# A change to a kernel

A Trainium2 kernel in raw Bass. Each change is traced through the code before it is run; then its result is given, and at the end why.

## The inputs

From the reference program:

~~~python
D_MODEL = 1024
BATCH = 1
SEQ = 1024
DEPTH = 2
N_EVEN = (DEPTH + 1) // 2
N_ODD = DEPTH // 2
HEAD_DIM = 64
ATTN_HEADS = D_MODEL // (2 * HEAD_DIM)
ATTN_KV_HEADS = max(1, ATTN_HEADS // 4)
WINDOW = 128
ATTN_BLOCK = 128
SSM_D_INNER = D_MODEL // 2
SSM_HEAD_DIM = 64
SSM_HEADS = SSM_D_INNER // SSM_HEAD_DIM
SSM_GROUPS = 2
SSM_D_STATE = 128
SSM_CONV = 4
SSM_CHUNK = 128
SSM_CONV_CH = SSM_D_INNER + 2 * SSM_GROUPS * SSM_D_STATE
Q_COLS = ATTN_HEADS * HEAD_DIM
KV_COLS = ATTN_KV_HEADS * HEAD_DIM
MIX_WIDTH = Q_COLS + SSM_D_INNER
IN_COLS = Q_COLS + 2 * KV_COLS + SSM_D_INNER + SSM_CONV_CH + SSM_HEADS
CONV_CH = D_MODEL
CONV_KERNEL = 31
MOE_GROUPS = 4
MOE_EXPERTS_PER_GROUP = 8
MOE_EXPERTS = MOE_GROUPS * MOE_EXPERTS_PER_GROUP
MOE_TOP_K = 2
EXPERT_FF = D_MODEL // 2
MOE_BLOCK = 128
RMS_EPS = 1e-6
LN_EPS = 1e-5
kernel_name = 'hybrid_swa_ssd_conformer_hmoe'
~~~

The reference program's inputs, by name, type and shape:

~~~text
x: float32 [1, 1024, 1024]
mix_norm_g: float32 [1, 1024]
w_in: float32 [1, 1024, 2312]
q_norm_g: float32 [1, 64]
k_norm_g: float32 [1, 64]
attn_sinks: float32 [1, 8]
ssm_conv_w: float32 [1, 4, 1024]
ssm_conv_b: float32 [1, 1024]
ssm_dt_bias: float32 [1, 8]
ssm_a_log: float32 [1, 8]
ssm_d: float32 [1, 8]
ssm_out_norm_g: float32 [1, 512]
w_out: float32 [1, 1024, 1024]
conv_norm_g: float32 [1, 1024]
conv_w_pw1: float32 [1, 1024, 2048]
conv_b_pw1: float32 [1, 2048]
conv_w_dw: float32 [1, 31, 1024]
conv_b_dw: float32 [1, 1024]
conv_ln_g: float32 [1, 1024]
conv_ln_b: float32 [1, 1024]
conv_w_pw2: float32 [1, 1024, 1024]
conv_b_pw2: float32 [1, 1024]
moe_norm_g: float32 [2, 1024]
moe_w_group: float32 [2, 1024, 4]
moe_b_group: float32 [2, 4]
moe_w_expert: float32 [2, 1024, 32]
moe_b_expert: float32 [2, 4, 8]
moe_w_gate_up: float32 [2, 32, 1024, 1024]
moe_w_down: float32 [2, 32, 512, 1024]
~~~

## The kernel

This version passes the check below. Parts that the changes do not touch are left out, as marked.

~~~python
from contextlib import ExitStack
import math
import numpy as np
import concourse.bass as bass
import concourse.mybir as mybir
from concourse.alu_op_type import AluOpType as ALU
F32 = mybir.dt.float32
I32 = mybir.dt.int32
BF16 = mybir.dt.bfloat16
ACT = mybir.ActivationFunctionType
AX = mybir.AxisListType
P = 128
D = 1024
T = 1024
NT = T // P
KD = D // P
# ... lines 17 to 29 left out
NE = NG * EG
# ... lines 31 to 37 left out
TB = 32
FIXED, FULL, LARGE = 2, 2, 14
# ... lines 40 to 42 left out
def capacities():
    n = NE - FIXED
    by_place = [3 * TB] * FIXED + [0] * n
    for nth in range(n):
        by_place[FIXED + place_of(nth)] = TB * (2 + (nth < FULL + LARGE) + (nth < FULL))
    return by_place
CAP = capacities()
class Link:
    def __init__(self, eng, sem, per=None):
        self.eng, self.sem, self.per, self.base, self.n = eng, sem, per, 0, 0
    def begin(self, turn):
        if self.per is not None and self.n:
            assert self.n == self.per, (self.n, self.per)
        self.base, self.n = turn * self.per, 0
    def __call__(self, ins):
        self.n += 1
        ins.then_inc(self.sem, 1)
        self.eng.wait_ge(self.sem, self.base + self.n)
# ... lines 61 to 82 left out
class Trunk:
    def __init__(self, nc, ins, out):
        self.nc, self.i, self.out = nc, ins, out
    def build(self):
        nc = self.nc
        with ExitStack() as ctx:
# ... lines 89 to 95 left out
            self.ps = ctx.enter_context(nc.psum_tensor("ps", [P, 8, 512], F32))
# ... lines 97 to 99 left out
            self.hbuf = nc.dram_tensor("h_rows", (T, D), F32).ap()
            self.ybuf = nc.dram_tensor("y_rows", (2 * T, D), F32).ap()
            self.dma_sems = [{n: ctx.enter_context(nc.semaphore(f"{n}_{layer}")) for n in (
                "table_made", "gathered0", "gathered1", "stored0", "stored1", "stored2", "stored3",
                "over_gathered", "over_stored")} for layer in range(2)]
# ... lines 105 to 115 left out
    I = k.i
# ... lines 117 to 123 left out
def mixer(k):
    nc, x, ident, upper, ones, mhalf, ps = k.nc, k.x, k.ident, k.upper, k.ones, k.mhalf, k.ps
    I = k.i
    G_IN, CONV_B, CONV_W, G_SSM, G_QK, ROWS = 0, 1, 2, 6, 7, 8
    with ExitStack() as ctx:
        sb = lambda name, shape, dt=F32: ctx.enter_context(nc.sbuf_tensor(name, shape, dt))
        sem = semaphores(nc, ctx)
# ... lines 131 to 208 left out
        dve_link, act_link, pool_link = sem("dve_link"), sem("act_link"), sem("pool_link")
# ... lines 210 to 236 left out
        def _(pool):
# ... lines 238 to 243 left out
            pool.affine_select(out=ident[:], in_=ident[:], compare_op=ALU.not_equal, fill=1.0, base=0,
                               pattern=[[-1, P]], channel_multiplier=1).then_inc(ident_ready, 1)
            pool.affine_select(out=upper[:], in_=upper[:], compare_op=ALU.is_ge, fill=0.0, base=0,
# ... lines 247 to 257 left out
            aff = dict(fill=NEG, base=0, pattern=[[-1, P]], channel_multiplier=1)
# ... lines 259 to 261 left out
            seen = dict(fill=NEG, base=0, pattern=[[1, P]], channel_multiplier=-1)
            pool.affine_select(out=mask[:, 1, 0:P], in_=mask[:, 1, 0:P], compare_op=ALU.is_gt, **seen).then_inc(consts, 1)
# ... lines 264 to 281 left out
            def dt_and_rows(c, p):
# ... lines 283 to 285 left out
                pool.tensor_tensor(ua[:], upper[:, :].unsqueeze(1).to_broadcast([P, NS, P]),
                                   a[:, :].unsqueeze(2).to_broadcast([P, NS, P]), ALU.mult).then_inc(ua_ready, 1)
# ... lines 288 to 293 left out
            def turn(c, p, nxt, nxt2, it):
                link.base, link.n = c * TURN_LINKS_POOL + first, 0
                pool.wait_ge(dec_ready, c + 1)
                pool.wait_ge(cb_out, c + 1)
                pool.tensor_tensor(mt[:, 0:4, :], dec[:, 0:4, :], cbm[:, 0:1, :].to_broadcast([P, 4, P]), ALU.mult).then_inc(mt_ready, 1)
                pool.tensor_tensor(mt[:, 4:8, :], dec[:, 4:8, :], cbm[:, 1:2, :].to_broadcast([P, 4, P]), ALU.mult).then_inc(mt_ready, 1)
                pool.wait_ge(xb_out, 2 * c + 2)
                pool.tensor_tensor(xde[:], xdt[:], se[:, 1, :].unsqueeze(2).to_broadcast([P, NS, DH]), ALU.mult).then_inc(xde_ready, 1)
# ... lines 302 to 321 left out
        def _(act):
# ... lines 323 to 408 left out
            def turn(c, p, nxt, nxt2, it):
                link.base, link.n = 2 * c + 2, 0
# ... lines 411 to 436 left out
        def _(dve):
            def normalise(c, p):
                dve.tensor_scalar(hn[:, :].unsqueeze(1), x[:, at(c), :], rstd[:, at(c)], None, ALU.mult).then_inc(hn_ready, 1)
            def hT_evacuate(c, p):
                dve.wait_ge(hn_turned, c + 1)
                for half in range(2):
                    dve.tensor_tensor(hT[:, 4 * half:4 * half + 4, :], ps[:, TR + half, :].rearrange("p (k t) -> p k t", k=4),
                                      par[:, 4 * half:4 * half + 4, G_IN:G_IN + 1].to_broadcast([P, 4, P]), ALU.mult).then_inc(hT_ready, 1)
            def qk_norm(c):
                dve.wait_ge(qk_squared, 2 * c + 2)
                dve.tensor_reduce(qk_ss[:, 0:NH], sq_q.rearrange("p (h d) -> p h d", d=DH), AX.X, ALU.add).then_inc(qk_summed, 1)
                dve.tensor_reduce(qk_ss[:, NH:NH + NKV], sq_k.rearrange("p (h d) -> p h d", d=DH), AX.X, ALU.add).then_inc(qk_summed, 1)
                dve.wait_ge(qk_rstd, c + 1)
                dve.tensor_tensor(qn[:].rearrange("p (h d) -> p h d", d=DH), q_raw[:].rearrange("p (h d) -> p h d", d=DH),
                                  qk_r[:, 0:8].unsqueeze(2).to_broadcast([P, NH, DH]), ALU.mult).then_inc(qk_normed, 1)
                for g in range(NKV):
                    ins = dve.tensor_scalar(kd[:, g, :, :], kvd[:, g * DH:(g + 1) * DH].unsqueeze(1).to_broadcast([P, 2, DH]),
# ... lines 454 to 471 left out
            link = Link(dve, dve_link)
# ... lines 473 to 475 left out
            turned = ps[:, S4, 0:KD * ROWS].rearrange("p (k n) -> p k n", k=KD)
            dve.tensor_copy(par[:, :, 0:G_QK], turned[:, :, 0:G_QK]).then_inc(par_ready, 1)
            dve.tensor_copy(par[:, 0:2, G_QK:ROWS], turned[:, 0:2, G_QK:ROWS]).then_inc(par_ready, 1)
# ... lines 479 to 489 left out
            def scores(c, p, g):
                dve.wait_ge(scored, 2 * c + g + 1)
                for b in range(2):
                    dve.tensor_tensor(s[:, g, 2 * b:2 * b + 2, :], ps[:, S4 + b, :].rearrange("p (j q) -> p j q", j=2),
                                      mask[:, p:p + 1, :].to_broadcast([P, 2, 2 * P]), ALU.add).then_inc(s_masked, 1)
                dve.wait_ge(s_masked, 4 * c + 2 * g + 2)
                dve.tensor_reduce(m[:, g, :], s[:, g, :, :], AX.X, ALU.max).then_inc(s_out, 1)
# ... lines 497 to 502 left out
            def yT_evacuate(c):
# ... lines 504 to 507 left out
                dve.tensor_tensor(yT[:, 4:8, :], ps[:, TR + 1, :].rearrange("p (k t) -> p k t", k=4),
                                  par[:, 4:8, G_SSM:G_SSM + 1].to_broadcast([P, 4, P]), ALU.mult).then_inc(yT_ready, 1)
# ... lines 510 to 514 left out
            def turn(c, p, nxt, nxt2, it):
                link.base, link.n = c * TURN + BEFORE, 0
# ... lines 517 to 527 left out
                dve.tensor_tensor(cbm[:], ps[:, B6, 0:256].rearrange("p (g l) -> p g l", g=2),
                                  upper[:, :].unsqueeze(1).to_broadcast([P, 2, P]), ALU.mult).then_inc(cb_out, 1)
# ... lines 530 to 532 left out
                link(dve.tensor_tensor(xskip[:].rearrange("p (h d) -> p h d", d=DH), xs, d_skip[:].unsqueeze(2).to_broadcast([P, NS, DH]), ALU.mult))
                dve.tensor_tensor(xdt[:], xs, dt[:, p, :].unsqueeze(2).to_broadcast([P, NS, DH]), ALU.mult).then_inc(xb_out, 1)
# ... lines 535 to 538 left out
                for g, bank in ((0, B7), (1, B6)):
                    rows = ps[:, bank, :].rearrange("p (h l) -> p h l", h=4)
                    dve.tensor_copy(sm[:, 2, 4 * g:4 * g + 4].unsqueeze(2), rows[:, :, P - 1:P]).then_inc(dve_link, 1)
# ... lines 542 to 545 left out
                dve.wait_ge(dve_link, link.base + link.n)
# ... lines 547 to 557 left out
                for g in range(2):
                    heads = lambda ap: ap.rearrange("p (j b d) -> p b j d", b=2, d=DH)
                    dve.tensor_tensor(heads(ycat[:, 256 * g:256 * g + 256]), heads(ps[:, S4, 256 * g:256 * g + 256]),
                                      rden[:, g, :].rearrange("p (b j) -> p b j", b=2).unsqueeze(3).to_broadcast([P, 2, 2, DH]),
                                      ALU.mult).then_inc(pv_out, 1)
                dve.wait_ge(y_done, c + 1)
                bc = lambda ap: ap.unsqueeze(2).to_broadcast([P, NS, DH])
# ... lines 565 to 739 left out
def moe(k, layer):
    nc, x, ident, upper, ones, mhalf, ps, I = k.nc, k.x, k.ident, k.upper, k.ones, k.mhalf, k.ps, k.i
    PAD = 1 << 16
    w_router, b_router, g_moe, gates = k.w_router[layer], k.b_router[layer], k.g_moe[layer], k.gates
    g_exp = k.g_exp[layer]
    blocks_of = [(q, tl) for q in range(NE) for tl in range(CAP[q] // TB)]
    first_of = [next(n for n, b in enumerate(blocks_of) if b[0] == q) for q in range(NE)]
    last_of = [first_of[q] + CAP[q] // TB - 1 for q in range(NE)]
    NB = len(blocks_of)
    NSORT = NE - FIXED
    with ExitStack() as ctx:
        sb = lambda name, shape, dt=F32: ctx.enter_context(nc.sbuf_tensor(f"{name}{layer}", shape, dt))
        sem = semaphores(nc, ctx, str(layer))
# ... lines 753 to 756 left out
        def early(shape):
            n = math.prod(shape[1:])
            b = 0 if used[0] + n <= KD * 2 * FF else 1
            flat = third[b][:, used[b]:used[b] + n]
            used[b] += n
            assert used[1] <= KF * D
            if len(shape) == 2:
                return flat
            names = "abc"[:len(shape) - 1]
            return flat.rearrange(f"p ({' '.join(names)}) -> p {' '.join(names)}", **dict(zip(names, shape[1:])))
# ... lines 767 to 769 left out
        hidx = sb("hidx", [P, NE], I32)
        yidx = sb("yidx", [P, P // TB, NE], I32)
        ss, rstd = sb("m_ss", [P, NT]), sb("m_rstd", [P, NT])
        h = early([P, 4, D])
        xT = sb("xT", [P, 2, KD, P])
        L = early([P, NT, NR])
        strict = early([P, P])
        desc = sb("desc", [P, NE])
        eid = sb("eid", [P, NE])
        pos_row = early([P, P])
# ... lines 780 to 783 left out
        slot_ids = sb("slot_ids", [P, 2, NT], I32)
        slot_next = sb("slot_next", [P, 2 * NT])
        pad = sb("pad", [P, MAX_OVER], I32)
        scan_mask = early([P, NE, NT + 1])
        gm, gw, wm = sb("gm", [P, NT]), sb("gw", [P, NT]), sb("wm", [P, NT])
        ge, go = sb("ge", [P, NT, NG]), sb("go", [P, NT, NG])
        E, W = early([P, NT, NE]), early([P, NT, NE])
        M = early([P, 2, NT, NE])
        M_flat = M[:, :, :, :].rearrange("p j i e -> p (j i) e")
        Msel = early([P, 2, NT, NE])
        Msel_flat = Msel[:, :, :, :].rearrange("p j i e -> p (j i) e")
        both = early([P, NE, NT + 1])
        top = [sb("top1_", [P, NT]), sb("top2_", [P, NT])]
        ex, den = sb("ex", [P, NT]), sb("m_den", [P, NT])
        pre = early([P, NE, NT + 1])
        rank = early([P, NE, NT])
        rank_sel, place_sel = early([P, 2 * NT]), early([P, 2 * NT])
        key = early([P, NE])
        cmp = early([P, NE, NE])
        nth = early([P, NSORT])
        up_to = early([P, NSORT])
        place = early([P, NE])
        V = early([P, 2 * NT, NE])
        R = early([P, 2 * NT, P])
# ... lines 808 to 813 stand in the diff
        cap_e, excess = early([P, NE]), early([P, NE])
        extra, incl, shift, oe = sb("extra", [P, NE]), sb("incl", [P, NE]), sb("shift", [P, NE]), sb("oe", [P, MAX_OVER])
        one_row = sb("one_row", [P, NE])
        pos, posf = sb("pos", [P, 2 * NT], I32), sb("posf", [P, 2 * NT])
        xg = sb("xg", [P, 2, D])
        sg = sb("sg", [P, 2, P])
        hh = sb("hh", [P, 2, P])
        hhT = sb("hhT", [P, 2, P])
        y = sb("my", [P, 4, D // 4])
        over_y = R[:, 0:NT, :].rearrange("p n t -> p (n t)")
        over_hh = R[:, NT:NT + KF, :]
        over_sg = R[:, NT + KF:2 * NT, :].rearrange("p n t -> p (n t)")
        over_slot = sb("over_slot", [P, 1], I32)
        over_h = sb("over_h", [P, 1])
        over_ih = sb("over_ih", [P, 1], I32)
        squared, rstd_ready, h_ready, x_turned, x_copied = sem("m_squared"), sem("m_rstd_ready"), sem("m_h_ready"), sem("m_turned"), sem("m_copied")
        h_stored = [sem(f"h_stored{n}_") for n in range(4)]
        scaled, routed, consts = sem("m_scaled"), sem("m_routed"), sem("m_consts")
# ... lines 832 to 837 stand in the diff
        wd_loaded = [sem(f"wd_loaded{p}_") for p in range(3)]
        zeroed = sem("zeroed")
        gathered = [k.dma_sems[layer][f"gathered{n}"] for n in range(2)]
        stored = [k.dma_sems[layer][f"stored{n}"] for n in range(4)]
        turned, xT_ready, gu_done, silu_ready, hh_ready = sem("e_turned"), sem("xT_ready"), sem("gu_done"), sem("silu_ready"), sem("hh_ready")
        hhT_ready, d_done, y_ready = sem("hhT_ready"), sem("d_done"), sem("e_y_ready")
        o_gathered, o_stored = k.dma_sems[layer]["over_gathered"], k.dma_sems[layer]["over_stored"]
        o_idx, o_index, o_turned, o_xT, o_gu, o_silu, o_hh, o_d, o_y, o_w = (sem(n) for n in (
            "o_idx", "o_index", "o_turned", "o_xT", "o_gu", "o_silu", "o_hh", "o_d", "o_y", "o_w"))
        waited, sp_waited = sem("e_waited"), sem("sp_waited")
        if layer == 1:
            y_loaded = [sem(f"y_loaded{i}_") for i in range(NT)]
            x_sum, out_done = sem("x_sum"), sem("out_done")
        w_gu = I["moe_w_gate_up"][layer].rearrange("e (p k) n -> e p k n", p=P)
        w_down = I["moe_w_down"][layer].rearrange("e (p k) n -> e p k n", p=P)
        y_quarters = k.ybuf.rearrange("t (g n) -> (t g) n", g=4)
        LOGITS, TABLE, RANKS, TOTALS, SPREAD = 4, 5, 6, 7, 0
        TRN, GU, Y = 0, 2, 6
        GATE, UP, DOWN = 2, 3, 4
        def load_gate_up(sp, e, p):
            sp.dma_start(wgu[:, p, :, :], w_gu[at(e)].rearrange("a p k n -> p (a k) n")).then_inc(gu_loaded[p], 16)
        def load_down(sp, e, p):
            sp.dma_start(wd[:, p, :, :], w_down[at(e)].rearrange("a p k n -> p (a k) n")).then_inc(wd_loaded[p], 16)
        def turns_over(eng, turn):
            n = eng.value_load(n_over[0:1, 0:1], min_val=0, max_val=MAX_OVER)
            with eng.If(n > 0):
                with eng.Fori(0, n) as j:
                    turn(j)
# ... lines 866 to 878 stand in the diff
                if q == 2:
                    sp.wait_ge(over_ready, 1)
                    for n in range(4):
                        sp.wait_ge(h_stored[n], 16 * NT // 4)
                else:
                    sp.wait_ge(gu_done, last_of[q - 3] + 1)
                load_gate_up(sp, e, q % 3)
# ... lines 886 to 891 stand in the diff
                sp.wait_ge(stored[n], 16 * len(range(n, NB, 4)))
            sp.wait_ge(table_made, 16 * 2 * NT)
            sp.wait_ge(over_ready, 1)
            def over(j):
                sp.dma_start(over_slot[:], k.token_slot[bass.ds(j * P, P), :]).then_inc(o_idx, 16)
                e = sp.value_load(over_expert[0:1, at(j)], min_val=0, max_val=NE - 1)
                sp.dma_start(wgu[:, 0, :, :], w_gu[at(e)].rearrange("a p k n -> p (a k) n")).then_inc(o_w, 16)
                sp.dma_start(wd[:, 0, :, :], w_down[at(e)].rearrange("a p k n -> p (a k) n")).then_inc(o_w, 16)
                sp.wait_ge(o_stored, j * 16 + 16)
                sp.sem_inc(sp_waited, 1)
            turns_over(sp, over)
            if layer == 1:
                for i in range(NT):
                    for j in range(2):
                        sp.dma_start(wgu[:, j, i, :], k.ybuf[j * T + i * P:j * T + (i + 1) * P, :]).then_inc(y_loaded[i], 16)
                for i in range(NT):
                    sp.wait_ge(x_sum, 2 * i + 2)
                    sp.dma_start(k.out[0, i * P:(i + 1) * P, :], x[:, i, :]).then_inc(out_done, 16)
                sp.wait_ge(out_done, 16 * NT)
        @block.scalar
        def _(act):
            junk = y[:, :, :].rearrange("p a n -> p (a n)")
            for i in range(NT):
# ... lines 915 to 918 left out
            for i in range(NT):
                if i >= 4:
                    act.wait_ge(h_stored[i % 4], 16 * (i // 4))
                act.activation(h[:, i % 4, :].rearrange("q (k p) -> q k p", k=KD), x[:, i, :].rearrange("q (p k) -> q k p", k=KD),
                               ACT.Copy, scale=rstd[:, i:i + 1]).then_inc(h_ready, 1)
                act.wait_ge(h_ready, i + 1)
# ... lines 925 to 951 left out
        def _(pool):
            link = Link(pool, pool_link)
            pool.memset(pad[:], PAD).then_inc(consts, 1)
            pool.memset(xg[:], 0.0).then_inc(zeroed, 1)
            pool.wait_ge(k.router_loaded, 16 * 6 * (layer + 1))
            pool.tensor_tensor(w_router[:, :, :], w_router[:, :, :], g_moe[:, :].unsqueeze(2).to_broadcast([P, KD, NR]), ALU.mult).then_inc(scaled, 1)
# ... lines 958 to 965 left out
            link(pool.affine_select(out=strict[:], in_=strict[:], compare_op=ALU.is_gt, fill=0.0, base=0,
                                    pattern=[[1, P]], channel_multiplier=-1))
            link(pool.iota(iota_i[:], [[1, P]], base=0, channel_multiplier=0))
            link(pool.iota(slot_ids[:], [[T, 2], [P, NT]], base=0, channel_multiplier=1))
            link(pool.tensor_copy(eid[:], iota_i[:, 0:NE]))
            link(pool.tensor_copy(place[:, 0:FIXED], iota_i[:, 0:FIXED]))
            link(pool.iota(iota_i[:], [[TB // 2, 2], [TB, P // TB], [1, TB // 2]], base=0, channel_multiplier=0))
            link(pool.tensor_copy(pos_row[:], iota_i[:]))
            link(pool.tensor_copy(slot_next[:], slot_ids[:].rearrange("p j i -> p (j i)")))
            link(pool.tensor_scalar(slot_next[:], slot_next[:], 1.0, None, ALU.add))
            link(pool.tensor_tensor(fold[:], ident[:, 0:NE], ident[:, NE:2 * NE], ALU.add))
            for g in range(2, P // NE):
                link(pool.tensor_tensor(fold[:], fold[:], ident[:, NE * g:NE * g + NE], ALU.add))
            link(pool.memset(quarter_f[:], 0.0))
            for g in range(1, 4):
                link(pool.affine_select(out=quarter_f[:, g:g + 1], in_=ones[:, 0:1], compare_op=ALU.is_ge, fill=0.0, base=-TB * g,
                                        pattern=[[0, 1]], channel_multiplier=1))
            link(pool.tensor_tensor(quarter[:], quarter_f[:, 1:2], quarter_f[:, 2:3], ALU.add))
            link(pool.tensor_tensor(quarter[:], quarter[:], quarter_f[:, 3:4], ALU.add))
            link(pool.tensor_scalar(quarter[:], quarter[:], 4.0, None, ALU.subtract))
            pool.tensor_scalar(desc[:], eid[:], -1.0, float(NE), ALU.mult, ALU.add).then_inc(consts, 1)
            last_h, last_y, last_slot = pool.to_reg(T - 1), pool.to_reg(8 * T - 1), pool.to_reg(MAX_OVER * P - 1)
            last_row = pool.to_reg(2 * T - 1)
            def gather(q):
                pool.indirect_dma_start(out=xg[:, q % 2, :], out_offset=None, in_=k.hbuf,
                                        in_offset=bass.IndirectOffsetOnAxis(ap=hidx[:, q:q + 1], axis=0),
                                        bounds_check=last_h, oob_is_err=False).then_inc(gathered[q % 2], 16)
            def scatter(n):
                q, tl = blocks_of[n]
                pool.wait_ge(y_ready, n + 1)
                pool.indirect_dma_start(out=y_quarters, out_offset=bass.IndirectOffsetOnAxis(ap=yidx[:, tl, q:q + 1], axis=0),
                                        in_=y[:, n % 4, :], in_offset=None, bounds_check=last_y,
                                        oob_is_err=False).then_inc(stored[n % 4], 16)
            def over_slots(n):
                pool.indirect_dma_start(out=k.token_slot, out_offset=bass.IndirectOffsetOnAxis(ap=pos[:, n:n + 1], axis=0),
                                        in_=slot_ids[:, n // NT, n % NT:n % NT + 1], in_offset=None, bounds_check=last_slot,
                                        oob_is_err=False).then_inc(table_made, 16)
            pool.wait_ge(zeroed, 1)
# ... lines 1004 to 1019 stand in the diff
                        pool.wait_ge(over_ready, 1)
                    over_slots(q - 4)
            def over(j):
                pool.wait_ge(o_index, j * 2 + 2)
                pool.sem_inc(waited, 1)
                pool.indirect_dma_start(out=xg[:, 0, :], out_offset=None, in_=k.hbuf,
                                        in_offset=bass.IndirectOffsetOnAxis(ap=over_ih[:, 0:1], axis=0),
                                        bounds_check=last_h, oob_is_err=False).then_inc(o_gathered, 16)
                pool.wait_ge(o_y, j * 2 + 2)
                pool.sem_inc(waited, 1)
                pool.indirect_dma_start(out=k.ybuf, out_offset=bass.IndirectOffsetOnAxis(ap=over_slot[:, 0:1], axis=0),
                                        in_=over_y, in_offset=None, bounds_check=last_row,
                                        oob_is_err=False).then_inc(o_stored, 16)
            turns_over(pool, over)
        @block.tensor
        def _(pe):
            def turn_x(i):
                if i >= 2:
                    pe.wait_ge(x_copied, 2 * i - 2)
                for j in range(KD):
                    mm = pe.transpose(ps[:, 2 * (i % 2) + j // 4, (j % 4) * P:(j % 4 + 1) * P], x[:, i, j * P:(j + 1) * P], ident[:])
                mm.then_inc(x_turned, 1)
            def route(i):
                pe.wait_ge(x_copied, 2 * i + 2)
                for j in range(KD):
                    mm = pe.matmul(ps[:, LOGITS, i * NR:(i + 1) * NR], xT[:, i % 2, j, :], w_router[:, j, :], start=(j == 0), stop=(j == KD - 1))
                mm.then_inc(routed, 1)
            for i in range(NT):
                turn_x(i)
                if i == 1:
                    pe.wait_ge(scaled, 1)
                if i:
                    route(i - 1)
            route(NT - 1)
            pe.wait_ge(both_ready, 1)
            pe.wait_ge(consts, 2)
            pe.matmul(ps[:, TOTALS, 0:NE * (NT + 1)], ones[:], both[:].rearrange("p e i -> p (e i)"), start=True, stop=True).then_inc(ranked, 1)
            pe.matmul(ps[:, RANKS, 0:NE * NT].rearrange("p (e i) -> p e i", i=NT), strict[:], both[:, :, 1:NT + 1], start=True, stop=True).then_inc(ranked, 1)
            for n in range(2 * NT):
                if n % NT == 0:
                    pe.wait_ge(rows_ready, n // NT + 1)
                g = n % 4
# ... lines 1062 to 1071 stand in the diff
                    columns = ps[:, TRN + j // 4, (j % 4) * P:(j % 4 + 1) * P]
                    if by_rank:
                        columns = columns.rearrange("p (b h t) -> p h b t", h=2, t=TB // 2)
                    mm = pe.transpose(columns, xg[:, buf, j * P:(j + 1) * P], ident[:])
                mm.then_inc(done, 1)
            def turn_expert(q):
                pe.wait_ge(gathered[q % 2], 16 * (q // 2 + 1))
                if q:
                    pe.wait_ge(xT_ready, 2 * q)
                turn_tokens(q % 2, turned)
            def gate_up(n):
                q, tl = blocks_of[n]
                if tl == 0:
                    pe.wait_ge(xT_ready, 2 * q + 2)
                    pe.wait_ge(gu_loaded[q % 3], 16 * (q // 3 + 1))
                if n >= 2:
                    pe.wait_ge(hh_ready, n - 1)
                for j in range(KD):
                    for g in range(4):
                        mm = pe.matmul(ps[TB * g:TB * g + TB, GU + n % 2, 0:2 * P].rearrange("p (a f) -> p a f", a=2),
                                       xT[:, q % 2, j, TB * tl:TB * tl + TB],
                                       wgu[:, q % 3, j, :].rearrange("p (a f) -> p a f", a=2)[:, :, P * g:P * g + P],
                                       start=(j == 0), stop=(j == KD - 1))
                mm.then_inc(gu_done, 1)
            def down(n):
                q, tl = blocks_of[n]
                pe.wait_ge(hhT_ready, n + 1)
                if tl == 0:
                    pe.wait_ge(wd_loaded[q % 3], 16 * (q // 3 + 1))
                if n >= 2:
                    pe.wait_ge(y_ready, n - 1)
                for j in range(KF):
                    for g in range(4):
# ... lines 1105 to 1111 stand in the diff
                gate_up(n)
                if n >= 1:
                    down(n - 1)
                if tl == 0 and q + 1 < NE:
                    turn_expert(q + 1)
            down(NB - 1)
            def over(j):
                pe.wait_ge(o_gathered, j * 16 + 16)
                turn_tokens(0, o_turned, by_rank=False)
                pe.wait_ge(o_xT, j * 2 + 2)
                pe.wait_ge(o_w, j * 32 + 32)
                for f in range(2 * KF):
                    for i in range(KD):
                        mm = pe.matmul(ps[:, GATE + f // KF, (f % KF) * P:(f % KF + 1) * P],
                                       wgu[:, 0, i, :].rearrange("p (a f k) -> p a k f", a=2, k=KF)[:, f // KF, f % KF, :], xT[:, 0, i, :],
                                       start=(i == 0), stop=(i == KD - 1))
                mm.then_inc(o_gu, 1)
                pe.wait_ge(o_hh, j + 1)
                for half in range(2):
                    for i in range(KF):
                        mm = pe.matmul(ps[:, DOWN + half, :], over_hh[:, i, :], wd[:, 0, i, 512 * half:512 * half + 512],
                                       start=(i == 0), stop=(i == KF - 1))
                mm.then_inc(o_d, 1)
# ... lines 1135 to 1137 left out
        def _(dve):
            link = Link(dve, dve_link)
            tt, ts, stt = dve.tensor_tensor, dve.tensor_scalar, dve.scalar_tensor_tensor
# ... lines 1141 to 1144 left out
            by_group = lambda ap: ap.unsqueeze(2).to_broadcast([P, NT, NG])
            by_expert = lambda ap: ap.unsqueeze(2).to_broadcast([P, NT, NE])
            in_tiles = lambda ap, n: ap.unsqueeze(1).to_broadcast([P, NT, n])
            by_slot = lambda ap, n: ap.unsqueeze(2).to_broadcast([P, 2 * NT, n])
            in_slots = lambda ap, n: ap.unsqueeze(1).to_broadcast([P, 2 * NT, n])
# ... lines 1150 to 1152 left out
            link(tt(L[:], ps[:, LOGITS, 0:NT * NR].rearrange("p (i n) -> p i n", i=NT), rstd[:, :].unsqueeze(2).to_broadcast([P, NT, NR]), ALU.mult))
            link(tt(L[:], L[:], in_tiles(b_router[:], NR), ALU.add))
            G = L[:, :, 0:NG]
            link(dve.tensor_reduce(gm[:], G, AX.X, ALU.max))
            tt(ge[:], G, by_group(gm[:]), ALU.subtract).then_inc(ge_in, 1)
            link(tt(go[:], G, by_group(gm[:]), ALU.is_equal))
            link(tt(go[:], go[:], in_tiles(desc[:, 0:NG], NG), ALU.mult))
            link(dve.tensor_reduce(wm[:], go[:], AX.X, ALU.max))
            link(tt(go[:], go[:], by_group(wm[:]), ALU.is_equal))
            link(ts(go[:], go[:], 1.0, -NEG, ALU.subtract, ALU.mult))
            link(tt(E[:].rearrange("p i (g e) -> p i g e", g=NG), L[:, :, NG:NR].rearrange("p i (g e) -> p i g e", g=NG),
                    go[:].unsqueeze(3).to_broadcast([P, NT, NG, EG]), ALU.add))
            for j in range(2):
                link(dve.tensor_reduce(top[j][:], E[:], AX.X, ALU.max))
                link(tt(W[:], E[:], by_expert(top[j][:]), ALU.is_equal))
                link(tt(W[:], W[:], in_tiles(desc[:], NE), ALU.mult))
                link(dve.tensor_reduce(wm[:], W[:], AX.X, ALU.max))
                link(tt(M[:, j, :, :], W[:], by_expert(wm[:]), ALU.is_equal))
                if j == 0:
                    link(stt(out=E[:], in0=M[:, 0, :, :], scalar=2 * NEG, in1=E[:], op0=ALU.mult, op1=ALU.add))
            tt(both[:, :, 1:NT + 1].rearrange("p e i -> p i e"), M[:, 0, :, :], M[:, 1, :, :], ALU.add).then_inc(both_ready, 1)
            tt(ex[:], top[1][:], top[0][:], ALU.subtract).then_inc(ex_in, 1)
            dve.wait_ge(ranked, 1)
            link(dve.tensor_tensor_scan(pre[:].rearrange("p e i -> p (e i)"), scan_mask[:].rearrange("p e i -> p (e i)"),
                                        ps[:, TOTALS, 0:NE * (NT + 1)], 0.0, ALU.mult, ALU.add))
            counts = pre[:, :, NT]
# ... lines 1179 to 1220 stand in the diff
            ts(yidx[:], yf[:], quarter[:, 0:1], None, ALU.add).then_inc(y_index, 1)
            def xT_evacuate(p, tokens, out):
                for half in range(2):
                    tt(xT[:, p, 4 * half:4 * half + 4, 0:tokens], ps[:, TRN + half, :].rearrange("p (k t) -> p k t", k=4)[:, :, 0:tokens],
                       g_exp[:, 4 * half:4 * half + 4].unsqueeze(2).to_broadcast([P, 4, tokens]), ALU.mult).then_inc(out, 1)
            by_k = lambda ap: ap.rearrange("q (f k) -> q k f", k=KF)
            def hidden(n):
                dve.wait_ge(silu_ready, n + 1)
                tt(hh[:, n % 2, :].rearrange("q (k f) -> q k f", k=KF), by_k(sg[:, n % 2, :]), by_k(ps[:, GU + n % 2, P:2 * P]), ALU.mult).then_inc(hh_ready, 1)
                dve.wait_ge(hh_ready, n + 1)
                if n >= 2:
                    dve.wait_ge(d_done, n - 1)
                dve.transpose(hhT[:, n % 2, :], hh[:, n % 2, :]).then_inc(hhT_ready, 1)
            def sort_weights():
                link(tt(cmp[:], eid[:, :].unsqueeze(2).to_broadcast([P, NE, NE]), place[:, :].unsqueeze(1).to_broadcast([P, NE, NE]), ALU.is_equal))
                link(tt(cmp[:], cmp[:], eid[:, :].unsqueeze(1).to_broadcast([P, NE, NE]), ALU.mult))
                link(dve.tensor_reduce(order_f[:], cmp[:], AX.X, ALU.add))
                dve.tensor_copy(order[:], order_f[:]).then_inc(order_ready, 1)
            def weigh_choices():
                dve.wait_ge(ex_out, 1)
                dve.wait_ge(ge_out, 1)
                link(dve.tensor_reduce(gw[:], ge[:], AX.X, ALU.add))
                link(dve.reciprocal(gw[:], gw[:]))
                link(ts(den[:], ex[:], 1.0, None, ALU.add))
                link(dve.reciprocal(den[:], den[:]))
                link(tt(gates[:, 0, :], gw[:], den[:], ALU.mult))
                link(tt(gates[:, 1, :], gates[:, 0, :], ex[:], ALU.mult))
            def count_overflow():
                cap = cap_e[:, FIXED:NE]
                dve.memset(cap_e[:, 0:FIXED], float(CAP[0])).then_inc(dve_link, 1)
                link.n += 1
                link(ts(cap, nth[:], float(FULL + LARGE), float(TB), ALU.is_lt, ALU.mult))
                link(ts(up_to[:], nth[:], float(FULL), float(TB), ALU.is_lt, ALU.mult))
                link(tt(cap, cap, up_to[:], ALU.add))
                link(ts(cap, cap, float(2 * TB), None, ALU.add))
                link(tt(excess[:], counts, cap_e[:], ALU.subtract))
                link(ts(extra[:], excess[:], 0.0, None, ALU.is_gt))
                for j in range(1, T // P):
                    link(stt(out=extra[:], in0=excess[:], scalar=float(j * P), in1=extra[:], op0=ALU.is_gt, op1=ALU.add))
            def place_overflow():
                link(dve.tensor_tensor_scan(incl[:], one_row[:], extra[:], 0.0, ALU.mult, ALU.add))
                link(dve.tensor_copy(n_over[:], incl[:, NE - 1:NE]))
                link(tt(cmp[:], incl[:].unsqueeze(1).to_broadcast([P, MAX_OVER, NE]), eid[:].unsqueeze(2).to_broadcast([P, MAX_OVER, NE]), ALU.is_le))
                link(dve.tensor_reduce(oe[:], cmp[:], AX.X, ALU.add))
                link(ts(oe[:], oe[:], float(NE - 1), None, ALU.min))
                link(dve.tensor_copy(over_expert[:], oe[:]))
                link(tt(shift[:], incl[:], extra[:], ALU.subtract))
                link(stt(out=shift[:], in0=shift[:], scalar=float(P), in1=cap_e[:], op0=ALU.mult, op1=ALU.subtract))
            def index_overflow():
                link(tt(E[:], rank[:].rearrange("p e i -> p i e"), in_tiles(cap_e[:], NE), ALU.is_lt))
                link(tt(W[:], rank[:].rearrange("p e i -> p i e"), in_tiles(shift[:], NE), ALU.add))
                link(stt(out=W[:], in0=E[:], scalar=float(PAD), in1=W[:], op0=ALU.mult, op1=ALU.add))
                for j in range(2):
                    link(tt(Msel[:, j, :, :], M[:, j, :, :], W[:], ALU.mult))
                link(dve.tensor_reduce(posf[:], Msel_flat, AX.X, ALU.add))
# ... lines 1276 to 1278 left out
            dve.wait_ge(turned, 1)
            xT_evacuate(0, CAP[0], xT_ready)
            count_overflow()
            for n in range(NB):
                q, tl = blocks_of[n]
                hidden(n)
                if tl == 0 and q + 1 < NE:
                    dve.wait_ge(turned, q + 2)
# ... lines 1287 to 1293 left out
            def over(j):
                dve.wait_ge(o_idx, j * 16 + 16)
                ts(over_h[:], over_slot[:], float(T), float(-T), ALU.is_ge, ALU.mult).then_inc(o_index, 1)
                dve.wait_ge(o_index, j * 2 + 1)
                tt(over_ih[:], over_slot[:], over_h[:], ALU.add).then_inc(o_index, 1)
# ... lines 1299 to 1301 left out
                tt(over_hh[:, :, :].rearrange("p k t -> p (k t)"), over_sg, ps[:, UP, :], ALU.mult).then_inc(o_hh, 1)
            turns_over(dve, over)
            for i in range(NT if layer == 1 else 0):
                dve.wait_ge(y_loaded[i], 32)
                for j in range(2):
                    stt(out=x[:, i, :], in0=wgu[:, j, i, :], scalar=gates[:, j, i:i + 1], in1=x[:, i, :],
# ... lines 1308 to 1311 left out
def load_conformer_rows(k, sp):
    I = k.i
    for at0, name, n in ((0, "conv_w_dw", TAPS), (C_GAIN, "conv_norm_g", 1), (C_BA, "conv_b_pw1", 2),
                         (C_BDW, "conv_b_dw", 1), (C_LNG, "conv_ln_g", 1), (C_LNB, "conv_ln_b", 1)):
        src = I[name][0] if n == TAPS else I[name].rearrange("a (n d) -> (a n) d", d=D)
        for half in range(2):
            sp.dma_start(k.c_rows[C_ROWS * half + at0:C_ROWS * half + at0 + n, :], src[:, D // 2 * half:D // 2 * half + D // 2]).then_inc(k.rows_loaded, 16)
def conformer(k):
    nc, x, ident, mhalf, ps, I = k.nc, k.x, k.ident, k.mhalf, k.ps, k.i
    PE_TAPS = (6, 2)
    CT = D // P
    HALF = T // 2
# ... lines 1324 to 1328 left out
    with ExitStack() as ctx:
        sb = lambda name, shape, dt=F32: ctx.enter_context(nc.sbuf_tensor(name, shape, dt))
        sem = semaphores(nc, ctx)
        w_pw2 = sb("w_pw2", [P, KD, D])
        conv = sb("conv", [P, CT, T])
        hT = sb("c_hT", [P, KD, T])
        u = sb("u", [P, CT, HALO + T])
# ... lines 1336 to 1350 left out
        turned, hT_low, hT_high, pool_link = sem("c_turned"), sem("hT_low"), sem("hT_high"), sem("c_pool_link")
# ... lines 1352 to 1371 left out
        def _(sp):
            for i in range(NT):
                sp.dma_start(y0[:, i, :], k.ybuf[i * P:(i + 1) * P, :]).then_inc(y_loaded[i], 16)
                sp.dma_start(y1[:, i, :], k.ybuf[T + i * P:T + (i + 1) * P, :]).then_inc(y_loaded[i], 16)
# ... lines 1376 to 1386 left out
        def _(pe):
            def turn_x(i):
# ... lines 1389 to 1395 left out
                mm.then_inc(turned, 1)
# ... lines 1397 to 1485 left out
        def _(act):
# ... lines 1487 to 1497 left out
            def spread(i):
                act.wait_ge(rstd_ready, i + 1)
                if i >= 2:
                    act.wait_ge(turned, i - 1)
                act.activation(scale[:, i % 2, :], ident[:], ACT.Copy, scale=rstd[:, i:i + 1]).then_inc(scale_ready, 1)
            def hT_evacuate(i):
                act.wait_ge(turned, i + 1)
# ... lines 1505 to 1535 left out
            for i in range(NT):
                square(i)
                if i >= 1:
                    spread(i - 1)
# ... lines 1540 to 1543 left out
            spread(NT - 1)
# ... lines 1545 to 1560 left out
        def _(pool):
# ... lines 1562 to 1567 left out
            pool.wait_ge(turned, NT)
# ... lines 1569 to 1577 left out
        def _(dve):
# ... lines 1579 to 1585 left out
            def hT_evacuate(i):
                dve.wait_ge(turned, i + 1)
                dve.tensor_tensor(hT[:, 0:4, i * P:(i + 1) * P], ps[:, TURN1 + 2 * (i % 2), :].rearrange("p (k t) -> p k t", k=4),
                                  par[:, 0:4, C_GAIN:C_GAIN + 1].to_broadcast([P, 4, P]), ALU.mult).then_inc(hT_low, 1)
# ... lines 1590 to 1659 left out
def kernel(**inputs):
# ... lines 1661 to 1668 left out
    out = nc.dram_tensor("out", (1, T, D), F32, kind="ExternalOutput").ap()
# ... lines 1670 to 1672 left out
~~~

## The check

Each version is built for the chip and then run in the instruction-level simulator with its race detector on. The run must end, and the outputs must be finite and agree with the reference within bounds. A version can fail by a data race, a semaphore race, a deadlock, NaN or inf, wrong values, a read of memory that it has not written, or a refusal by the build. The simulator fills memory that was never written with NaN and refuses most reads of bytes that still belong to an earlier tile.

## Change 1, to the kernel above

~~~diff
--- before.py
+++ after.py
@@ -808,6 +808,7 @@
         tabT = early([P, P])
         tabT_rows = early([P, P // TB, P])
         fold = sb("fold", [P, NE])
+        fold_sorted, place_col = early([P, NE]), early([P, 1])
         empty, wrap, hf = early([P, NE]), early([P, NE]), early([P, NE])
         empty_y, yf = early([P, P // TB, NE]), early([P, P // TB, NE])
         order_f = early([P, NE])
@@ -832,6 +833,7 @@
         ge_in, ge_out, ex_in, ex_out = sem("ge_in"), sem("ge_out"), sem("ex_in"), sem("ex_out")
         both_ready, ranked, rows_ready, tabled = sem("both_ready"), sem("ranked"), sem("rows_ready"), sem("tabled")
         tab_ready, spread, h_index, y_index, order_ready = sem("tab_ready"), sem("spread"), sem("h_index"), sem("y_index"), sem("order_ready")
+        fold_ready = sem("fold_ready")
         over_ready, padded, table_made = sem("over_ready"), sem("padded"), k.dma_sems[layer]["table_made"]
         dve_link, pool_link = sem("m_dve_link"), sem("m_pool_link")
         gu_loaded = [sem(f"gu_loaded{p}_") for p in range(3)]
@@ -866,13 +868,13 @@
         block = ctx.enter_context(nc.Block())
         @block.sync
         def _(sp):
-            for p in range(FIXED):
-                load_gate_up(sp, p, p)
-                load_down(sp, p, p)
+            load_gate_up(sp, 0, 0)
+            load_down(sp, 0, 0)
             sp.wait_ge(consts, 1)
             sp.dma_start(k.token_slot.rearrange("(p n) a -> p (n a)", p=P), pad[:]).then_inc(padded, 16)
-            if layer == 0:
-                load_conformer_rows(k, sp)
+            sp.wait_ge(h_ready, NT)
+            load_gate_up(sp, 1, 1)
+            load_down(sp, 1, 1)
             sp.wait_ge(order_ready, 1)
             for q in range(FIXED, NE):
                 e = sp.value_load(order[0:1, q:q + 1], min_val=0, max_val=NE - 1)
@@ -886,6 +888,8 @@
                 if q > 2:
                     sp.wait_ge(d_done, last_of[q - 3] + 1)
                 load_down(sp, e, q % 3)
+            if layer == 0:
+                load_conformer_rows(k, sp)
             sp.wait_ge(gu_done, NB)
             sp.wait_ge(d_done, NB)
             for n in range(4):
@@ -1004,16 +1008,20 @@
             for n in range(4):
                 pool.wait_ge(h_stored[n], 16 * NT // 4)
             pool.wait_ge(h_index, 1)
-            for q in range(2):
+            for q in range(FIXED):
                 gather(q)
+            pool.wait_ge(h_index, 2)
+            pool.wait_ge(turned, 1)
+            pool.wait_ge(gathered[0], 16)
+            gather(2)
             pool.wait_ge(y_index, 1)
             for q in range(NE):
-                if q + 2 < NE:
-                    pool.wait_ge(turned, q + 1)
-                    pool.wait_ge(gathered[q % 2], 16 * (q // 2 + 1))
-                    gather(q + 2)
                 for n in range(first_of[q], last_of[q] + 1):
                     scatter(n)
+                    if n == first_of[q] and q + 3 < NE:
+                        pool.wait_ge(turned, q + 2)
+                        pool.wait_ge(gathered[(q + 1) % 2], 16 * ((q + 1) // 2 + 1))
+                        gather(q + 3)
                 if 4 <= q < 4 + 2 * NT:
                     if q == 4:
                         pool.wait_ge(padded, 16)
@@ -1062,10 +1070,12 @@
                 mm = pe.matmul(ps[NE * g:NE * g + NE, TABLE, 0:P], V[:, n, :], R[:, n, :], start=(n < 4), stop=(n >= 2 * NT - 4))
             mm.then_inc(tabled, 1)
             pe.wait_ge(tab_ready, 1)
-            pe.matmul(ps[:, SPREAD, 0:NE], tabT[:], fold[:], start=True, stop=True).then_inc(spread, 1)
+            pe.matmul(ps[:, SPREAD, 0:FIXED], tabT[:], fold[:, 0:FIXED], start=True, stop=True).then_inc(spread, 1)
             pe.wait_ge(tab_ready, 3)
+            pe.wait_ge(fold_ready, 1)
+            pe.matmul(ps[:, TOTALS, 0:NE], tabT[:], fold_sorted[:], start=True, stop=True).then_inc(spread, 1)
             for b in range(P // TB):
-                mm = pe.matmul(ps[:, RANKS, b * NE:(b + 1) * NE], tabT_rows[:, b, :], fold[:], start=True, stop=True)
+                mm = pe.matmul(ps[:, RANKS, b * NE:(b + 1) * NE], tabT_rows[:, b, :], fold_sorted[:], start=True, stop=True)
             mm.then_inc(spread, 1)
             def turn_tokens(buf, done, by_rank=True):
                 for j in range(KD):
@@ -1105,7 +1115,6 @@
                         mm = pe.matmul(ps[TB * g:TB * g + TB, Y + n % 2, 0:D // 4], hhT[:, n % 2, TB * j:TB * j + TB],
                                        wd[:, q % 3, j, D // 4 * g:D // 4 * g + D // 4], start=(j == 0), stop=(j == KF - 1))
                 mm.then_inc(d_done, 1)
-            pe.wait_ge(h_index, 1)
             turn_expert(0)
             for n in range(NB):
                 q, tl = blocks_of[n]
@@ -1179,42 +1188,44 @@
             dve.wait_ge(ranked, 2)
             tt(rank[:], ps[:, RANKS, 0:NE * NT].rearrange("p (e i) -> p e i", i=NT), pre[:, :, 0:NT], ALU.add).then_inc(dve_link, 1)
             link.n += 1
+            dve.wait_ge(dve_link, link.base + link.n)
+            link(tt(V[:, 0:NT, :], M[:, 0, :, :], rank[:].rearrange("p e i -> p i e"), ALU.mult))
+            link(tt(V[:, NT:2 * NT, :], M[:, 1, :, :], rank[:].rearrange("p e i -> p i e"), ALU.mult))
+            link(dve.tensor_reduce(rank_sel[:], V[:], AX.X, ALU.add))
+            link(tt(V[:], M_flat, by_slot(slot_next[:], NE), ALU.mult))
+            for j in range(2):
+                tt(R[:, NT * j:NT * j + NT, :], pos_row[:, :].unsqueeze(1).to_broadcast([P, NT, P]),
+                   rank_sel[:, NT * j:NT * j + NT].unsqueeze(2).to_broadcast([P, NT, P]), ALU.is_equal).then_inc(rows_ready, 1)
             link(stt(out=key[:], in0=counts, scalar=float(NE), in1=desc[:], op0=ALU.mult, op1=ALU.add))
             late = key[:, FIXED:NE]
             link(tt(cmp[:, 0:NSORT, 0:NSORT], late.unsqueeze(1).to_broadcast([P, NSORT, NSORT]), late.unsqueeze(2).to_broadcast([P, NSORT, NSORT]), ALU.is_gt))
+            dve.wait_ge(tabled, 1)
+            dve.tensor_copy(tabT[:], ps[:, TABLE, 0:P]).then_inc(tab_ready, 1)
             link(dve.tensor_reduce(nth[:], cmp[:, 0:NSORT, 0:NSORT], AX.X, ALU.add))
+            def row_index(tab, q0, q1):
+                ts(empty[:, q0:q1], tab, 0.0, float(PAD), ALU.is_equal, ALU.mult).then_inc(dve_link, 1)
+                link.n += 1
+                link(ts(wrap[:, q0:q1], tab, float(T), float(-T), ALU.is_gt, ALU.mult))
+                link(stt(out=hf[:, q0:q1], in0=tab, scalar=-1.0, in1=empty[:, q0:q1], op0=ALU.add, op1=ALU.add))
+                tt(hidx[:, q0:q1], hf[:, q0:q1], wrap[:, q0:q1], ALU.add).then_inc(h_index, 1)
+            dve.wait_ge(spread, 1)
+            row_index(ps[:, SPREAD, 0:FIXED], 0, FIXED)
+            for half in range(2):
+                dve.tensor_copy(tabT_rows[:].rearrange("p b (g h t) -> p h b g t", h=2, t=TB // 2)[:, half, :, :, :],
+                                ps[:, TABLE, half * P // 2:(half + 1) * P // 2].rearrange("p (b t) -> p b t", t=TB // 2).unsqueeze(2)
+                                .to_broadcast([P, P // TB, 4, TB // 2])).then_inc(tab_ready, 1)
             late_place = place[:, FIXED:NE]
             link(ts(up_to[:], nth[:], 2.0, None, ALU.mult))
             link(stt(out=late_place, in0=nth[:], scalar=float(TURNS), in1=up_to[:], op0=ALU.add, op1=ALU.min))
             link(ts(up_to[:], nth[:], float(LAST_FULL), None, ALU.is_ge))
             link(stt(out=up_to[:], in0=nth[:], scalar=float(1 - 2 * LAST_FULL - TURNS), in1=up_to[:], op0=ALU.add, op1=ALU.mult))
             link(stt(out=late_place, in0=late_place, scalar=float(FIXED), in1=up_to[:], op0=ALU.add, op1=ALU.add))
-            tt(Msel_flat, M_flat, in_slots(place[:], NE), ALU.mult).then_inc(dve_link, 1)
-            link.n += 1
-            link(tt(V[:, 0:NT, :], M[:, 0, :, :], rank[:].rearrange("p e i -> p i e"), ALU.mult))
-            link(tt(V[:, NT:2 * NT, :], M[:, 1, :, :], rank[:].rearrange("p e i -> p i e"), ALU.mult))
-            dve.tensor_reduce(rank_sel[:], V[:], AX.X, ALU.add).then_inc(dve_link, 1)
-            link.n += 1
-            link(dve.tensor_reduce(place_sel[:], Msel_flat, AX.X, ALU.add))
-            link(tt(V[:], in_slots(eid[:], NE), by_slot(place_sel[:], NE), ALU.is_equal))
-            link(tt(V[:], V[:], by_slot(slot_next[:], NE), ALU.mult))
-            for j in range(2):
-                tt(R[:, NT * j:NT * j + NT, :], pos_row[:, :].unsqueeze(1).to_broadcast([P, NT, P]),
-                   rank_sel[:, NT * j:NT * j + NT].unsqueeze(2).to_broadcast([P, NT, P]), ALU.is_equal).then_inc(rows_ready, 1)
-            dve.wait_ge(tabled, 1)
-            dve.tensor_copy(tabT[:], ps[:, TABLE, 0:P]).then_inc(tab_ready, 1)
-            for half in range(2):
-                dve.tensor_copy(tabT_rows[:].rearrange("p b (g h t) -> p h b g t", h=2, t=TB // 2)[:, half, :, :, :],
-                                ps[:, TABLE, half * P // 2:(half + 1) * P // 2].rearrange("p (b t) -> p b t", t=TB // 2).unsqueeze(2)
-                                .to_broadcast([P, P // TB, 4, TB // 2])).then_inc(tab_ready, 1)
-            dve.wait_ge(spread, 1)
-            tab = ps[:, SPREAD, 0:NE]
-            ts(empty[:], tab, 0.0, float(PAD), ALU.is_equal, ALU.mult).then_inc(dve_link, 1)
-            link.n += 1
-            link(ts(wrap[:], tab, float(T), float(-T), ALU.is_gt, ALU.mult))
-            link(stt(out=hf[:], in0=tab, scalar=-1.0, in1=empty[:], op0=ALU.add, op1=ALU.add))
-            tt(hidx[:], hf[:], wrap[:], ALU.add).then_inc(h_index, 1)
+            link(tt(fold_sorted[:], fold[:], place[:], ALU.mult))
+            link(dve.tensor_reduce(place_col[:], fold_sorted[:], AX.X, ALU.add))
+            ts(fold_sorted[:], eid[:], place_col[:, 0:1], None, ALU.is_equal).then_inc(fold_ready, 1)
             dve.wait_ge(spread, 2)
+            row_index(ps[:, TOTALS, FIXED:NE], FIXED, NE)
+            dve.wait_ge(spread, 3)
             rows = ps[:, RANKS, 0:P // TB * NE].rearrange("p (b e) -> p b e", e=NE)
             link(ts(empty_y[:], rows, 0.0, float(PAD), ALU.is_equal, ALU.mult))
             link(stt(out=yf[:], in0=rows, scalar=4.0, in1=empty_y[:], op0=ALU.mult, op1=ALU.add))
~~~

### Trace

1. The hunks, in order.
- Hunk 1: two new `early` buffers, `fold_sorted` [128,32] and `place_col` [128,1].
- Hunk 2: new semaphore `fold_ready`.
- Hunk 3 (SP): expert 1 weights now load after `h_ready` reaches NT=8; the conformer rows leave the start.
- Hunk 4 (SP): the conformer rows go after the expert load loop.
- Hunk 5 (Pool): `gather(2)` before the loop; gathers run three ahead, after the first scatter of each expert.
- Hunk 6 (PE): SPREAD (bank 0) holds only 2 columns; a new matmul into TOTALS (bank 7); row matmuls into RANKS (bank 6) use `fold_sorted`; `spread` now ends at 3.
- Hunk 7 (PE): `pe.wait_ge(h_index, 1)` removed.
- Hunk 8 (DVE): the table is built by expert instead of by place, `hidx` is written in two pieces, and the place computation moves later.

2. Space. `early` fills part 0 up to 8*2*512 = 8192 floats, then part 1 up to 4*1024 = 4096. The printed buffers up to `key` use 7360 in part 0. `cmp` (1024) goes to part 1; `nth`, `up_to`, `place`, `V` and `tabT` bring part 0 to 8092; `R` and `tabT_rows` bring part 1 to 3584. The new 33 floats make part 0 8125; `empty` and `wrap` reach 8189; `hf` moves to part 1. Then `hf`, `empty_y`, `yf`, `order_f`, `cap_e` and `excess` take part 1 from 3584 to 3968, under 4096. Lines 767 to 769 and 780 to 783 are left out and could hold further `early` buffers, so 128 floats of slack is what the printed lines show. No `sb` grows.

3. Does the by-expert table mean the same thing? Before, V was one-hot over place times `slot_next`. Now `link(tt(V[:], M_flat, by_slot(slot_next[:], NE), ALU.mult))` is one-hot over expert. The TABLE matmuls give rows (g, e) for four groups g. `fold` is 1 at ((g,e), e). `fold*place` summed over the free axis gives `place_col[(g,e)] = place[e]`, since `place` derives from totals made with `ones` and is the same on every partition. `eid == place_col` is then one-hot at the place of e, so tabT.T @ fold_sorted sums groups and permutes columns to places. Places 0 and 1 are `iota_i[:, 0:FIXED]`, so experts 0 and 1 keep their columns and `fold[:, 0:FIXED]` is right for them. The numbers match the old path. `Msel` is rewritten in `index_overflow` before its reduction; `place_sel` simply loses its use.

4. Is every DVE intermediate ready when read? `rank` gets a `dve_link` increment and an explicit wait before V reads it. V is overwritten after the `rank_sel` reduction, which `link` waits for. V's final write is also linked, so `rows_ready` on R covers both PE operands. `fold_sorted` is written, reduced, and overwritten with a completed `link` between each. The pointer scalar `place_col[:, 0:1]` is waited for, which the Trainium skill's Vector page requires because the pipeline drain alone leaves such a scalar stale. Operands are fp32 in SBUF from partition 0, so that page's differing-quadrant condition does not arise.

5. Has DVE a right to read `fold`? Pool writes `fold` with linked operations before `pool.tensor_scalar(desc[:], ...).then_inc(consts, 1)`. DVE already reads `desc` early and `slot_next` later; its own wait is in left-out lines. Since `desc` is the last of that Pool chain, any ordering that covers it covers `fold`.

6. The semaphore chain between PE and DVE, by hand. R raises `rows_ready` to 2; PE raises `tabled`; DVE copies `tabT` (`tab_ready` 1); PE writes SPREAD (`spread` 1); DVE runs `row_index` 0..2 (`h_index` 1), then two row copies (`tab_ready` 3), then the places and `fold_ready` 1. PE, past 3 and `fold_ready`, writes TOTALS (`spread` 2) and RANKS (`spread` 3). DVE waits 2, writes `hidx[:, 2:32]` (`h_index` 2), waits 3 and makes `yidx`. Each wait meets an increment that does not depend on it; no cycle.

7. Bank 7: are old and new users separated? The scan reading TOTALS was linked before anything that led to `fold_ready`. Afterwards Y is banks 6 and 7, so `down(1)` reuses bank 7 and `down(0)` bank 6. `down(n)` waits `hhT_ready >= n+1`, raised in `hidden(n)`, after both `row_index` and the linked reads of RANKS. While DVE reads bank 7, PE may be writing bank 6, which is a different bank. `rank` likewise finished reading bank 6 before `rows_ready`.

8. Bank 0 after the removed wait. TRN is 0, so could `turn_expert(0)` overwrite SPREAD while DVE reads it? All three reads of `tab` are waited for inside `row_index` before the `hidx` write raises `h_index`. Pool waits `h_index` 1 before `gather(0)`, and `turn_expert(0)` waits `gathered[0] >= 16`. The order survives through the DMA.

9. The split `hidx`. Gathers 0 and 1 read columns 0 and 1 while DVE writes 2 to 31: disjoint bytes. `pool.wait_ge(h_index, 2)` precedes `gather(2)` and all later ones. `empty`, `wrap`, `hf` are also split by columns.

10. The gather schedule. `gather(2)` into xg buffer 0 waits `turned` 1 and `gathered[0]` 16. q=0: `gather(3)` into buffer 1 waits `turned` 2 and `gathered[1]` 16. q=1: `gather(4)` waits `turned` 3 and `gathered[0]` 32, which is gathers 0 and 2. q=14: `gather(17)`, buffer 1, waits `turned` 16 and `gathered[1]` 128, the eight gathers 1 to 15. q=28: `gather(31)` waits `turned` 30; q=29 on issues none. Each expert is gathered once and only one gather per buffer semaphore is in flight.

11. Could the scatter before the gather block? `scatter(first_of[q])` needs `down(first_of[q])`, which PE issues after `gate_up(first_of[q]+1)`. The least capacity is 64, two blocks, so that is still expert q. `turn_expert(q+1)`, giving `turned` q+2, is issued before that `down`; its rows came from the gather at Pool's iteration q-2 (or the prologue). So the Pool wait is met by then and the remaining scatters are not held.

12. SP. `h_ready` gets 8 increments from ACT, whose printed waits are on `h_stored`, not on SP weights. Expert 1 weights go to slot 1, with `gu_loaded[1]` and `wd_loaded[1]` counts unchanged. Is slot 2, which holds the `early` area, overwritten too soon? The q=2 load waits `order_ready`, `over_ready` and `h_stored`. The new buffers were consumed by `spread` 3, which DVE waited for before it reached `count_overflow`, hence before the overflow work behind `over_ready`.

13. Conformer rows late in SP's queue: does layer 0 need them earlier? The printed PE, Pool and DVE code of `moe` names no `rows_loaded`; the loads still all issue, and SP reaches them once the PE progress semaphores allow the last expert load. The conformer's own wait is left out.

14. Weighing. Wrong values close by step 3, PSUM reuse by 7 and 8, deadlock by 6 and 11. What is left is the unseen `early` total and left-out waits. The riskiest new access is `turn_expert(0)` into bank 0 without the direct wait, closed by `pe.wait_ge(gathered[q % 2], 16 * (q // 2 + 1))` behind Pool's `h_index` wait. The forecast is a pass.

Verdict before the run: it passes the check (chance of passing: 87 in 100).

### Result

The version passed the check. It also gave the right result on a Trainium2 chip.

## Why change 1 passed

A near version failed with a data race:

~~~text
RaceCondition: Single-core race (core 0)
READ(wgu0) without proper synchronization with prior op WRITE(wgu0) which is DVE instruction #731, but this READ is only synchronized with DVE instructions through #730.
Prior Instruction I-9935 : DVE TensorTensor wait:S[ranked0]>=2 out=[dt.float32@wgu0_set+23424:[[24576, 128], [1, 256]]] in=[dt.float32@ps_set+3072:[[4096, 128], [1, 256]], dt.float32@wgu0_set+23136:[[24576, 128], [9, 32], [1, 8]]] op=AluOpType.add  update:S[m_dve_link0]++1
[cut]
~~~

From that version to this one:

~~~diff
--- before.py
+++ after.py
@@ -1189,4 +1189,5 @@
             tt(rank[:], ps[:, RANKS, 0:NE * NT].rearrange("p (e i) -> p e i", i=NT), pre[:, :, 0:NT], ALU.add).then_inc(dve_link, 1)
             link.n += 1
+            dve.wait_ge(dve_link, link.base + link.n)
             link(tt(V[:, 0:NT, :], M[:, 0, :, :], rank[:].rearrange("p e i -> p i e"), ALU.mult))
             link(tt(V[:, NT:2 * NT, :], M[:, 1, :, :], rank[:].rearrange("p e i -> p i e"), ALU.mult))
~~~

The change moves the two V products to stand directly behind the op that writes `rank`. That op is not wrapped in `link`; it only does `.then_inc(dve_link, 1)` and `link.n += 1`, and neither makes the next op wait for it. The passing version adds `dve.wait_ge(dve_link, link.base + link.n)` before `link(tt(V[:, 0:NT, :], M[:, 0, :, :], rank[:]...` reads it.

The near version lacks exactly that line. Its message names the prior op as the DVE add waiting on `ranked0` >= 2, reading PSUM and updating `m_dve_link0`: the `rank` add. The READ is synchronized only through DVE #730, while the write is #731. The reader's own line is cut, but the one differing line makes the first V product the likely reader.

In the kernel before the change the same unwaited add stood there, but `link(stt(out=key[:]...` came next, and its wait counts the add too, long before V read `rank`.

The rule, which the message bears out: a DVE read of what the previous DVE op wrote needs a wait or an explicit drain between the two; by the skill's Vector page the automatic DRAIN after each op does not make it safe.

The trace in hindsight. The forecast was right. Step 4 decided it: "`rank` gets a `dve_link` increment and an explicit wait before V reads it". Step 14 nevertheless ranked the bank 0 reuse as the riskiest access; the near version's run points to `rank`.

Step 6's counts of `tab_ready` 3, `spread` 3 and `h_index` 2 recount correctly. 

Steps 2, 5 and 13 rested on left-out lines: other `early` buffers, DVE's wait on Pool's constants, and the conformer's waits. The pass settles the space total, and for the simulator the `fold` read and the late conformer rows.

To carry over. When DVE instructions are moved, check each op that increments its link semaphore without waiting: a consumer that becomes its next neighbour needs a wait that the intervening linked op used to supply.
